# A change to a kernel

A Trainium2 kernel in raw Bass. Each change is traced through the code before it is run; then its result is given, and at the end why.

## The inputs

From the reference program:

~~~python
D_MODEL = 1024
BATCH = 1
SEQ = 512
DEPTH = 1
HEAD_DIM = 64
ROPE_THETA = 10000.0
RMS_EPS = 1e-6
NEG_INF = -1e30
Q_BLOCK = 64
A_HEADS = 8
IDX_HEADS = 8
IDX_DIM = 32
DSA_TOPK_MAX = 256
B_HEADS = 8
B_KV_HEADS = 2
B_GROUP = B_HEADS // B_KV_HEADS
CMP_LEN = 32
CMP_STRIDE = 16
CMP_HIDDEN = 128
SLC_LEN = 64
SLC_TOPN = 16
WINDOW = 512
N_GROUPS = 4
EXPERTS_PER_GROUP = 8
N_EXPERTS = N_GROUPS * EXPERTS_PER_GROUP
TOP_K_INNER = 2
D_EXPERT = 256
MOE_BLOCK = 256
IN_SPLITS = (A_HEADS * HEAD_DIM, HEAD_DIM, HEAD_DIM, IDX_HEADS * IDX_DIM, IDX_DIM, IDX_HEADS,
             B_HEADS * HEAD_DIM, 6 * B_KV_HEADS * HEAD_DIM, 3 * B_HEADS, D_MODEL, D_MODEL)
IN_WIDTH = sum(IN_SPLITS)
SPLIT_POINTS = tuple(int(v) for v in np.cumsum(IN_SPLITS)[:-1])
N_HEADS = 8
QK_NOPE_DIM = 128
QK_ROPE_DIM = 64
V_HEAD_DIM = 128
Q_LORA_RANK = 3 * D_MODEL // 8
KV_LORA_RANK = D_MODEL // 4
Q_BLOCK_2 = 128
CONV_CHANNELS = D_MODEL
CONV_WIDTH = 31
D_FF = 4 * D_MODEL
N_BRANCHES = 2
def setup_inputs(seed=0):
    out = dict(first_inputs(seed))
    for name, value in second_inputs(seed + 1).items():
        if name != "x":
            out[name + "_2"] = value
    for name, value in third_inputs(seed + 2).items():
        if name != "x":
            out[name + "_3"] = value
    return out
def setup_inputs(seed=0):
    import zlib
    import numpy as np
    out = dict(_drawn_inputs(seed))
    spreads = {}
    factors = {'b_group': 8.0, 'fox_bf_3': 4.84}
    for name, (base, spread) in spreads.items():
        noise = np.random.default_rng([zlib.crc32(name.encode()), seed]).standard_normal(out[name].shape)
        drawn = base * np.exp(spread * noise) if base else spread * noise
        out[name] = jnp.asarray(drawn.astype(out[name].dtype))
    for name, factor in factors.items():
        out[name] = (out[name] * factor).astype(out[name].dtype)
    return out
~~~

## The kernel

This version passes the check below. Parts that the changes do not touch are left out, as marked.

~~~python
from collections import deque
from contextlib import ExitStack
import numpy as np
import concourse.bass as bass
from concourse import mybir
ALU = mybir.AluOpType
ACT = mybir.ActivationFunctionType
F32 = mybir.dt.float32
F32R = mybir.dt.float32r
U32 = mybir.dt.uint32
I32 = mybir.dt.int32
AX = mybir.AxisListType.X
P = 128
L = 512
D = 1024
NT = 4
# ... lines 17 to 75 left out
        self.sem, self.n, self.at = sem, 0, {}
# ... lines 77 to 89 left out
        self.go, self.own, self.ends, self.name = engine, own, ends, name
        self.passed, self.last, self.tile = {}, None, 0
    def wait_ge(self, sem, val):
        if val and self.passed.get(sem, 0) < val:
            self.passed[sem] = val
            self.go.wait_ge(sem, val)
    def inc(self, signal, key=None, by=1):
        signal.n += by
        if key is not None:
            assert signal.at.get(key, signal.n) == signal.n, key
            signal.at[key] = signal.n
        self.last = (signal.sem, signal.n)
        return signal.sem, by
# ... lines 103 to 108 left out
        self.slot, self.pieces, self.before, self.freed, self.also = slot, pieces, before, None, []
class Norm:
    def __init__(self, tag, K, n, acc, ring, root, bank):
        self.tag, self.K, self.n, self.acc, self.ring, self.root, self.bank = tag, K, n, acc, ring, root, bank
    def square(self, k):
        return self.acc if k == 0 else self.ring[(k - 1) % len(self.ring)]
def build(nc, a, out):
    with ExitStack() as ctx:
# ... lines 117 to 124 left out
        KB = 1024
        RBASE = (nc.sbuf_base + 31) // 32 * 32
        sb("region", [P, 42 * KB + 8])
        def at(name, off, shape, dt=F32):
            return nc.alloc_sbuf_tensor_at(name, shape, dt, offset=RBASE + off)
        NSLOT = 4
        slots = [at(f"w{i}", 16 * KB * i, [P, 4096]) for i in range(NSLOT)]
# ... lines 132 to 136 left out
        pair = [(at(f"ws{i}h", o * KB, [P, 1024], F32R), at(f"ws{i}l", (o + 4) * KB, [P, 1024], F32R))
                for i, o in enumerate((48, 56, 160))]
        ps = [ctx.enter_context(nc.psum_tensor(f"ps{i}", [P, 512], F32)) for i in range(8)]
        tm = [sb(f"t{i}", [P, 512]) for i in range(8)]
# ... lines 141 to 143 left out
        col = sb("col", [P, 36])
# ... lines 145 to 160 left out
        mm, tp = signal("s_mm"), signal("s_tp")
        ev, hi, own_a = signal("s_ev"), signal("s_hi"), signal("s_act")
        dv, lo, own_v = signal("s_dv"), signal("s_lo"), signal("s_dve")
# ... lines 164 to 166 left out
        in_sw, in_z = signal("s_sw"), [signal("s_z0"), signal("s_z1")]
# ... lines 168 to 177 left out
        ident, ones = C("ident"), C("ones")
# ... lines 179 to 184 left out
        slabs, in_slot = [], {}
        def slab(slot, pieces):
            slabs.append(Slab(slot, pieces, in_slot.get(slot)))
            in_slot[slot] = len(slabs) - 1
            return len(slabs) - 1
        def columns(slot, w, cols, K=8):
            n = sum(m for _, m in cols)
            pieces, off = [], 0
            for c0, m in cols:
                pieces.append((slots[slot][:, 0:K * n].rearrange("p (k n) -> p k n", k=K)[:, :, off:off + m],
                               w[:, c0:c0 + m].rearrange("(k p) n -> p k n", p=P)))
                off += m
            s = slab(slot, pieces)
            return s, slots[slot][:, 0:K * n].rearrange("p (k n) -> p k n", k=K)
        def landed(s):
            return land[slabs[s].slot](s)
        tiles, in_pair, next_pair = [], {}, [0]
        def tile(s, v, K, ring=(0, 1, 2)):
            b = ring[next_pair[0] % len(ring)]
            next_pair[0] += 1
            tiles.append((s, v, K, b, in_pair.get(b)))
            in_pair[b] = len(tiles) - 1
        def stream(slot, w, cols, K=8, ring=(0, 1, 2)):
            s, v = columns(slot, w, cols, K)
            first = len(tiles)
            for c in range(0, sum(m for _, m in cols), P):
                tile(s, v[:, :, c:min(c + P, v.shape[2])], K, ring)
            slabs[s].freed = (lo, ("lo", len(tiles) - 1))
# ... lines 213 to 216 left out
        def act_hi(e, upto):
            while e.tile <= min(upto, e.tile_end):
                t = e.tile
                e.wait_ge(*landed(tiles[t][0]))
                if tiles[t][4] is not None:
                    e.wait_ge(*mm(("tile", tiles[t][4])))
                A_(e).activation(pair_of(t)[0], tiles[t][1], ACT.Copy).then_inc(*e.inc(hi, ("hi", t)))
                e.tile += 1
        def dve_lo(e, upto):
            while e.tile <= min(upto, e.tile_end):
                t = e.tile
                e.wait_ge(*hi(("hi", t)))
                p = pair_of(t)
                e.go.tensor_tensor(p[1], tiles[t][1], p[0].bitcast(F32), ALU.subtract).then_inc(*e.inc(lo, ("lo", t)))
                e.tile += 1
        def A_(e):
            return e.go
        def pe_tile(e, t, bank, src, arrived=None):
            e.wait_ge(*lo(("lo", t)))
            p, K = pair_of(t), tiles[t][2]
            for k in range(K):
                high, low = (s[k] if isinstance(s, list) else s[:, k, :] for s in src[0:2])
                if arrived is not None:
                    e.wait_ge(*arrived(k))
                e.go.matmul(bank, p[0][:, k, :], high, start=k == 0, stop=False)
                e.go.matmul(bank, p[0][:, k, :], low, start=False, stop=False)
                i = e.go.matmul(bank, p[1][:, k, :], high, start=False, stop=k == K - 1)
            i.then_inc(*e.inc(mm, ("tile", t)))
        def products(e, bank, pairs, key):
            n = len(pairs)
            for j, (lt, rt) in enumerate(pairs):
                i = e.go.matmul(bank, lt, rt, start=j == 0, stop=j == n - 1)
            i.then_inc(*e.inc(mm, key))
# ... lines 250 to 253 left out
        def pair_at(name, off):
            return (at(name + "_hi", off * KB, [P, 8, 512], F32R), at(name + "_lo", (off + 16) * KB, [P, 8, 512], F32R))
# ... lines 256 to 272 left out
        def act_root(e, N):
            e.wait_ge(*mm((N.tag, "sum")))
            e.wait_ge(*dv("eps"))
            e.go.activation(N.root, N.bank[:, 0:NT], ACT.Sqrt, bias=eps, scale=1.0 / N.n).then_inc(*e.inc(ev, (N.tag, "root")))
# ... lines 277 to 279 left out
        def pe_spread(e, N):
            e.wait_ge(*dv((N.tag, "recip")))
            items = []
# ... lines 283 to 299 left out
        def act_root_of(e, N):
            e.wait_ge(*dv((N.tag, "sum")))
            e.go.activation(N.root, N.root, ACT.Sqrt, bias=eps, scale=1.0 / N.n).then_inc(*e.inc(ev, (N.tag, "root")))
        def dve_row(e, N):
            e.wait_ge(*mm((N.tag, "row")))
# ... lines 305 to 308 left out
        def dve_angles(e, tag, w, pos, ang, kk):
            o = CCOL["invf"][0]
            e.go.tensor_scalar(ang, pos, con[:, o + w:o + w + 1], None, ALU.mult).then_inc(*e.inc(own_v))
            e.wait_ge(*e.last)
            for j, shift in ((0, 0.25), (1, 0.0)):
                dst = tabs[:, 2 * w + j, :]
                e.go.tensor_scalar(kk, ang, 1.0 / TWO, shift, ALU.mult, ALU.add).then_inc(*e.inc(own_v))
                e.wait_ge(*e.last)
                e.go.tensor_scalar(kk, kk, 12582912.0, 12582912.0, ALU.add, ALU.subtract).then_inc(*e.inc(own_v))
                e.wait_ge(*e.last)
                e.go.scalar_tensor_tensor(out=dst, in0=kk, scalar=-c1, in1=ang, op0=ALU.mult, op1=ALU.add).then_inc(*e.inc(own_v))
                e.wait_ge(*e.last)
                e.go.scalar_tensor_tensor(out=dst, in0=kk, scalar=-c2, in1=dst, op0=ALU.mult, op1=ALU.add).then_inc(*e.inc(own_v))
                e.wait_ge(*e.last)
                e.go.scalar_tensor_tensor(out=dst, in0=kk, scalar=-c3, in1=dst, op0=ALU.mult, op1=ALU.add).then_inc(*e.inc(own_v))
                e.wait_ge(*e.last)
                if shift:
                    e.go.tensor_scalar(dst, dst, float(np.pi / 2), None, ALU.add).then_inc(*e.inc(own_v))
                    e.wait_ge(*e.last)
                e.go.tensor_scalar(dst, dst, 3.1415925, -3.1415925, ALU.min, ALU.max).then_inc(*e.inc(dv, (tag, "ang", w, j)))
                e.wait_ge(*e.last)
        def act_sines(e, tag, w):
            for j in range(2):
                e.wait_ge(*dv((tag, "ang", w, j)))
                dst = tabs[:, 2 * w + j, :]
                e.go.activation(dst, dst, ACT.Sin).then_inc(*e.inc(ev, (tag, "sin", w, j)))
        cos64, sin64, cos32, sin32 = (tabs[:, j, :] for j in range(4))
        w1 = a["w_in"]
        room = Room(arena, ARENA)
# ... lines 338 to 341 left out
        kcr, vcr = room(512), room(512)
        ksl, kwi = room(512), room(512)
        vsl, vwi = room(4, 128), room(4, 128)
        kc, vc = room(2, 32), room(2, 64)
        room.top = 12288
        oaT, obT = room(4, 512), room(4, 512)
        otok = [room(512) for _ in range(4)]
# ... lines 349 to 383 stand in the diff
            for j in range(2):
                e.go.dma_start(x[:, 4 * j:4 * j + 4, :], a["xT"][512 * j:512 * j + 512, :].rearrange("(k p) n -> p k n", p=P)
                               ).then_inc(*e.inc(in_x[j], "x", 16))
            e.go.dma_start(con[:], a["consts"]).then_inc(*e.inc(in_con, "con", 16))
            src = a["positions"]
# ... lines 389 to 411 stand in the diff
                    e.go.activation(dst, b[:, 0:128], ACT.Copy).then_inc(*e.inc(own_a))
                    e.go.activation(gi[:, i, 24:32], b[:, 152:160], ACT.Copy).then_inc(*e.inc(own_a))
                    e.go.activation(gi[:, i, 0:24], b[:, 128:152], ACT.Sigmoid).then_inc(*e.inc(ev, ("p1", g)))
                elif g < 4 or kind == "both":
# ... lines 416 to 421 stand in the diff
                        for q in range(2):
                            e.go.dma_start(z2[which][0:64, q, :], raw[64 * q:64 * q + 64, :]).then_inc(*e.inc(in_z[which], None, 16))
# ... lines 424 to 430 stand in the diff
                dve_fold(e, n1, k)
            dve_recip(e, n1)
            dve_row(e, n1)
            e.wait_ge(*in_con("con"))
# ... lines 435 to 456 stand in the diff
                    e.wait_ge(*dv(("roped", r - 4)))
# ... lines 458 to 463 stand in the diff
            pe_spread(e, n1)
            def swap(g):
                r = nth[g]
                e.wait_ge(*ev(("p1", g)))
                if r >= 3:
                    e.wait_ge(*dv(("sw", r - 3)))
                else:
                    e.wait_ge(*dv(("h1", 7)))
# ... lines 472 to 491 stand in the diff
            v = Z[:, :, t:t + 1]
# ... lines 493 to 552 stand in the diff
                self.keys, self.on_dve, self.banks, self.other = keys, on_dve, banks, taken or {}
            def bank(self, key):
                return ps[self.banks[self.nth[key] % len(self.banks)]]
# ... lines 556 to 559 left out
            def free(self, key):
                j = self.nth[key] - len(self.banks)
                return self.taken(self.keys[j]) if j >= 0 else None
            def wait(self, e, key):
                if self.free(key) is not None:
                    e.wait_ge(*self.free(key))
            def pe(self, e, key, items):
                self.wait(e, key)
                turns(e, items, key)
            def take(self, e, key, dst, src):
                e.wait_ge(*tp(key))
                if self.on_dve(key):
                    e.go.tensor_copy(dst, src).then_inc(*e.inc(dv, ("take", key)))
                else:
                    e.go.activation(dst, src, ACT.Copy).then_inc(*e.inc(ev, ("take", key)))
# ... lines 575 to 590 left out
        def scores_at(t):
            i, s = t // PER + 1, t % PER
            return (i, s) if s < 8 and i < NT else None
        turn_at = {last_of[4 * i + br] + 7: (i, br == 3) for i in range(NT) for br in (2, 3)}
        fin_at = {last_of[q] + 4: q for q in last_of}
        score_keys, turn_keys, taken1, score_free = [], [], {}, {}
        for t in range(LAST):
# ... lines 598 to 603 left out
            if scores_at(t):
                i, hh = scores_at(t)
                turn_keys.append(("sc", 8 * (i - 1) + hh))
                taken1["sc", 8 * (i - 1) + hh] = (ev, ("relu", 8 * (i - 1) + hh))
            if t in turn_at:
                turn_keys.append(("turn", *turn_at[t]))
        for k_ in score_keys:
            taken1[k_] = (dv, ("mx", k_[1])) if k_[0] == "c" else (ev, ("exp", k_[1]))
# ... lines 612 to 622 stand in the diff
            m, s = divmod(t - GATE0, GSTEP)
            return (m, s) if 0 <= m < 16 else (None, None)
        def mask1(i):
            return cm(0) if i == 0 else work[i % 2][:, 0:P * (i + 1)]
        def parts1(u):
            kind, i, hh = u
            if kind == "d":
                return half(qa, 64 * (hh % 2), hh // 2), half(ka, 64 * (hh % 2))
            return half(qbr, 64 * (hh // 4), hh % 4), half(ksl if kind == "s" else kwi, 64 * (hh // 4))
        def vs1(u, j):
            kind, i, hh = u
            if kind == "d":
                return va[:, j, :]
            return (vsl if kind == "s" else vwi)[:, j, 64 * (hh // 4):64 * (hh // 4) + 64]
# ... lines 637 to 643 left out
        def sv_of(t):
            return tm[t % 4][:, 0:256].rearrange("p (h n) -> p h n", h=8)[:, :, 0:31]
# ... lines 646 to 651 stand in the diff
            def score(t):
                kind, i, hh = units1[t]
                n = P * (i + 1)
                if kind == "c":
                    for g in range(2):
                        key = ("c", t, g)
                        scores1.wait(e, key)
                        products_at(e, [(scores1.bank(key)[:, 32 * q:32 * q + 31], half(qbn, 64 * g, q)[:, P * i:P * i + P],
                                         half(kc, 64 * g, g)[:, 0:31]) for q in range(4)], ("s", t) if g else ("s0", t))
                else:
                    q_, k_ = parts1(units1[t])
                    scores1.wait(e, ("u", t))
                    products(e, scores1.bank(("u", t))[:, 0:n], [(q_[:, P * i:P * i + P], k_[:, 0:n])], ("s", t))
            for t in range(LAST):
                if t % 2 == 0:
                    for u in (t, t + 1):
# ... lines 668 to 681 stand in the diff
                        g.then_inc(*e.inc(mm, ("tile", gate_t[m])))
                if 0 <= t - 2 < NU:
                    u = t - 2
                    kind, i, hh = units1[u]
                    if kind == "c":
# ... lines 687 to 695 left out
                if sc:
# ... lines 697 to 700 left out
                    products(e, turns1.bank(key)[:, 0:n], [(qi[p0:p0 + 32, hh // 4, P * i:P * i + P], ki[p0:p0 + 32, 0:n])], key)
                if 0 <= t - 3 < NU:
                    u = t - 3
                    kind, i, hh = units1[u]
# ... lines 705 to 716 left out
                if t in turn_at:
                    i, w_ = turn_at[t]
                    e.wait_ge(*dv(("fin", 4 * i + (3 if w_ else 2))))
# ... lines 720 to 722 left out
        def take1(e, t, mine):
            if 0 <= t - 2 < NU:
                u = t - 2
                kind, i, hh = units1[u]
# ... lines 727 to 732 left out
            if t in turn_at:
                key = ("turn", *turn_at[t])
                i, w_ = turn_at[t]
                if turns1.on_dve(key) == mine:
                    turns1.take(e, key, (oaT if w_ else obT)[:, :, P * i:P * i + P], turns1.bank(key)[:].rearrange("p (c n) -> p c n", c=4))
        def att1_act(e):
            e.tile_end = gate_t[15]
            e.wait_ge(*dv(("roped", len(turned_) - 1)))
            for t in range(LAST):
                if t < NU:
                    kind, i, hh = units1[t]
# ... lines 744 to 747 left out
                    if kind == "c":
                        e.go.activation(sv_of(t), sv_of(t), ACT.Exp, scale=-1.0).then_inc(*e.inc(ev, ("exp", t)))
                    else:
                        e.go.activation(tm[t % 4][:, 0:n], scores1.bank(("u", t))[:, 0:n], ACT.Exp, bias=M[:, hh:hh + 1], scale=-1.0,
# ... lines 752 to 754 left out
                if sc:
                    i, hh = sc
                    k, n = 8 * (i - 1) + hh, P * (i + 1)
# ... lines 758 to 772 stand in the diff
                    if m + 2 < 16:
                        act_hi(e, gate_t[m + 2])
        def att1_dve(e):
            e.tile_end = gate_t[15]
            side = side0 = sel = None
            for t in range(LAST):
                if t < NU:
                    kind, i, hh = units1[t]
# ... lines 781 to 783 left out
                    if kind == "c":
# ... lines 785 to 793 left out
                        e.go.tensor_tensor(sv, sv, wide(M[:, 0:8], 31), ALU.subtract).then_inc(*e.inc(dv, ("mx2", t)))
# ... lines 795 to 802 left out
                if t < NU and ni < NT:
# ... lines 804 to 814 left out
                    elif st == 8:
                        e.wait_ge(*side)
                        e.go.tensor_tensor(acc[:, 0:n], acc[:, 0:n], cm(ni), ALU.subtract).then_inc(*e.inc(own_v))
# ... lines 818 to 823 left out
                if t < NU and t % PER == 0 and t // PER:
                    i = t // PER
                    n, acc = P * (i + 1), work[i % 2]
# ... lines 827 to 830 left out
                if 0 <= t - 1 < NU and units1[t - 1][0] == "c":
                    i = units1[t - 1][1]
                    M, S, R = sums(batch(t - 1))
                    sv = sv_of(t - 1)
                    e.wait_ge(*ev(("exp", t - 1)))
# ... lines 836 to 848 stand in the diff
                if t in fin_at:
                    q = fin_at[t]
# ... lines 851 to 865 left out
                    elif br == 3:
# ... lines 867 to 883 left out
                    slabs[sg].freed = (lo, ("lo", self.tiles[-1]))
# ... lines 885 to 895 left out
        def merge_act(e, M, ready=None, then=None):
            for m in range(8):
# ... lines 898 to 904 left out
                e.wait_ge(*mm(("tile", M.tiles[m])))
# ... lines 906 to 914 left out
        def merge_dve(e, M, then=None):
            for m in range(8):
# ... lines 917 to 922 left out
                g, b, dst = tm[m % 3][:], ps[3 + m % 3][:], M.dst[:, m, :]
# ... lines 924 to 933 left out
                if M.add:
                    e.wait_ge(*e.last)
                    e.go.tensor_tensor(dst, dst, g, ALU.add).then_inc(*e.inc(dv, (M.tag, "used", m)))
# ... lines 937 to 955 left out
        for j, (c, w_) in enumerate(((0, "w_br_a"), (0, "w_br_b"), (1, "w_br_a"), (1, "w_br_b"))):
# ... lines 957 to 971 left out
        def mixE_act(e):
            e.tile_end = E_END - 1
            act_hi(e, yE_t[1])
            for w_ in range(2):
                e.wait_ge(*tp(("turn", NT - 1, w_ == 0)))
            for w_ in range(2):
                for k in range(4):
                    e.wait_ge(*turns1.taken(("turn", NT - 1, w_ == 0)))
                    e.go.activation(brE[w_][0][k], brE[w_][2][:, k, :], ACT.Copy).then_inc(*e.inc(ev, ("brE", w_, k)))
# ... lines 981 to 983 left out
            def high(k):
                e.wait_ge(*dv(("mE", k)))
                e.wait_ge(*mm(("tile", gate_t[15])))
                e.go.activation(hpE[0][:, k, :], merged1[:, k, :], ACT.Copy).then_inc(*e.inc(ev, ("hpE2", k)))
# ... lines 988 to 1005 left out
        def mixE_dve(e):
            e.tile_end = E_END - 1
            for w_ in range(2):
                e.wait_ge(*tp(("turn", NT - 1, w_ == 1)))
# ... lines 1010 to 1014 left out
            for w_ in range(2):
                for k in range(4):
                    e.wait_ge(*ev(("brE", w_, k)))
                    e.go.tensor_tensor(brE[w_][1][k], brE[w_][2][:, k, :], brE[w_][0][k].bitcast(F32), ALU.subtract
                                       ).then_inc(*e.inc(dv, ("brE", w_, k)))
# ... lines 1020 to 1043 left out
        def mixE_pe(e):
            for w_ in (False, True):
                e.wait_ge(*turns1.taken(("turn", NT - 1, w_)))
            e.wait_ge(*dv(("fin", 15)))
            for j in range(16):
                w_ = j % 2
# ... lines 1050 to 1064 left out
        room = Room(arena, ARENA)
# ... lines 1066 to 1075 left out
        room.top = (room.top + 7) // 8 * 8
# ... lines 1077 to 1085 left out
        room.top = 19464
# ... lines 1087 to 1109 left out
        def route_pe(e):
            def row(j):
# ... lines 1112 to 1128 left out
            both = ohm.rearrange("p i n -> p (i n)")
# ... lines 1130 to 1295 left out
        def more_sp(e):
            for h_ in range(2 * NMAIN, 2 * NB):
# ... lines 1298 to 1300 left out
                for j, _ in moe_w[h_]:
                    s = slabs[j]
                    e.wait_ge(*slabs[s.before].freed[0](slabs[s.before].freed[1]))
                    dst, src = s.pieces[0]
# ... lines 1305 to 1472 left out
        room = Room(arena, ARENA)
# ... lines 1474 to 1477 left out
        room.top = ARENA - 2 * 542 - 248
# ... lines 1479 to 1498 left out
        slabs[s_kv].freed = (mm, ("vv", 7))
# ... lines 1500 to 1628 left out
        def dealt(t):
            for j, end in enumerate(fill_end):
                if t < end:
                    first = fill_end[j - 1] if j else 0
# ... lines 1633 to 1636 left out
        def fill_pe(e, upto):
            while e.fill < upto:
# ... lines 1639 to 1643 left out
                p, k, w_ = pair_of(fill_t[j]), r // 3, r % 3
# ... lines 1645 to 2032 left out
        room = Room(at("arena3", 112 * KB, [P, 12288]), 12288)
# ... lines 2034 to 2045 left out
        slabs[s].freed = (lo, ("lo", tG))
# ... lines 2047 to 2373 left out
        room.top = FOX
# ... lines 2375 to 2448 left out
        def fox_act(e):
            for t in range(-1, NF):
# ... lines 2451 to 2457 left out
                for q, hh in plan_f[t]:
# ... lines 2459 to 2462 left out
                    if q == "row":
                        e.wait_ge(*mm(("F", "row", hh)))
# ... lines 2465 to 2481 left out
        def fox_dve(e):
            def wt(t):
                if 0 <= t < 32:
                    hh, i = unit3[t]
                    n = P * (i + 1)
                    if i == 3:
                        e.wait_ge(*ev(("F", "ev", "row", hh)))
# ... lines 2489 to 2518 left out
        W = 528
# ... lines 2520 to 2548 left out
        def pool_act(e):
            for g in range(4):
                for q in range(4):
                    j, k = 4 * g + q, 2 * g + q - 2
                    act_hi(e, pool_t[g][q] + 2)
                    if q >= 2:
                        e.wait_ge(*mm(("tile", pool_t[g][q])))
                        e.wait_ge(*dv(("yP", k - 4)))
                        e.go.activation(tm[k % 4][:], ps[j % 3][:], ACT.Silu).then_inc(*e.inc(ev, ("pu", j)))
        def pool_dve(e):
# ... lines 2559 to 2567 left out
            for g in range(4):
                for m in range(2):
# ... lines 2570 to 2579 left out
                    dd, u, sw = dbuf[g % 2][m], psum_[0][:, 16:W], psum_[g + 1][:, 16:W]
# ... lines 2581 to 2585 left out
                    e.go.tensor_tensor(sw[:, 0:16], sw[:, 0:16], rc3[:, 16 * g:16 * g + 16], ALU.mult).then_inc(*e.inc(own_v))
                    e.wait_ge(*e.last)
                    e.go.tensor_tensor(dd[:, 0:16], sw[:, 0:16], u[:, 0:16], ALU.subtract).then_inc(*e.inc(dv, ("dd", g, m)))
# ... lines 2589 to 2593 left out
        def mix3_pe(e, n, banks):
            for w_ in banks:
                e.wait_ge(*w_)
            merge_pe(e, m3[n], hp3)
        def out3_act(e):
            e.wait_ge(*mm(("tile", m3[2].tiles[7])))
# ... lines 2600 to 2631 left out
        def load_slabs(e, upto):
            while e.tile < upto:
                s = slabs[e.tile]
                if s.before is not None:
                    e.wait_ge(*slabs[s.before].freed[0](slabs[s.before].freed[1]))
                for other, key in s.also:
                    e.wait_ge(*other(key))
                for j, (dst, src) in enumerate(s.pieces):
                    e.go.dma_start(dst, src).then_inc(*e.inc(land[s.slot], e.tile if j == len(s.pieces) - 1 else None, 16))
                e.tile += 1
        def sp_program(e):
# ... lines 2643 to 2649 left out
            for r in out_row:
                e.wait_ge(*r("row"))
# ... lines 2652 to 2659 left out
            load_slabs(e, SP_)
            pool_sp(e)
            load_slabs(e, len(slabs))
# ... lines 2663 to 2669 stand in the diff
            moe_pe(e, 0, NMAIN)
            if_more(e, lambda e: moe_pe(e, NMAIN, NB), [mm, tp])
            back_pe(e)
# ... lines 2673 to 2681 left out
            mix3_pe(e, 1, [dv(("take", ("F", "ot", 31)))])
            pool_pe(e)
            mix3_pe(e, 2, [ev(("pu", 15)), dv(("pu", 13)), dv(("yP", 7))])
# ... lines 2685 to 2691 stand in the diff
            moe_act(e, 0, NMAIN)
            if_more(e, lambda e: moe_act(e, NMAIN, NB), [ev])
# ... lines 2694 to 2728 left out
        def pool_program(e):
            for r in out_row:
                e.wait_ge(*r("row"))
# ... lines 2732 to 2794 left out
~~~

## The check

Each version is built for the chip and then run in the instruction-level simulator with its race detector on. The run must end, and the outputs must be finite and agree with the reference within bounds. A version can fail by a data race, a semaphore race, a deadlock, NaN or inf, wrong values, a read of memory that it has not written, or a refusal by the build. The simulator fills memory that was never written with NaN and refuses most reads of bytes that still belong to an earlier tile.

## Change 1, to the kernel above

~~~diff
--- before.py
+++ after.py
@@ -349,35 +349,55 @@
         work = [room(512) for _ in range(2)]
         mx8 = room(8)
         hid = room(2, 64)
-        pe_row = room(2, P)
         small_w = room(256)
         pe_b = room(2, 32)
         HP_A = 96
+        hpE = pair_at("hpa", 16)
+        pair.extend((at(f"wp{j}h", 80 * KB + 4 * 14336 + 8 * KB * j, [P, 1024], F32R),
+                     at(f"wp{j}l", 80 * KB + 4 * 14336 + 8 * KB * j + 4 * KB, [P, 1024], F32R)) for j in range(2))
         sA, wA = columns(0, w1, [(0, 512)])
-        sB, wB = columns(1, w1, [(512, 64), (512, 64), (576, 64), (640, 256)])
-        sC, wC = columns(2, w1, [(936 + 64 * m + 256 * g, 64) for m in range(4) for g in range(2)])
         sD, wD = columns(3, w1, [(1448, 512)])
-        sE, wE = columns(0, w1, [(1960, 280), (928, 8), (896, 32), (896, 32), (896, 32), (896, 32)])
+        cmp_v = [slots[0][:, 2048 * j:2048 * j + 2048].rearrange("p (t n) -> p t n", n=P) for j in range(2)]
+        sT = slab(0, [(v_, a[n_].rearrange("(t p) n -> p t n", p=P)) for v_, n_ in zip(cmp_v, ("w1_k", "w1_v"))])
+        sB, wB = columns(3, w1, [(512, 64), (512, 64), (576, 64), (640, 256)])
+        sC, wC = columns(0, w1, [(936 + 64 * m + 256 * g, 64) for m in range(4) for g in range(2)])
+        sE, wE = columns(3, w1, [(1960, 280), (928, 8), (896, 32), (896, 32), (896, 32), (896, 32)])
         first = [(sA, wA, P * m, P, None, "rope", qa[:, m, :]) for m in range(4)]
+        first += [(sD, wD, 0, P, None, "copy", kcr), (sD, wD, 128, P, None, "copy", vcr)]
+        first += [(sD, wD, 256, P, None, "rope", ksl)]
+        first += [(sD, wD, 384, P, i, "copy", vsl[:, i, :]) for i in range(NT)]
         first += [(sB, wB, 0, P, None, "rope", ka)]
         first += [(sB, wB, 192 + P * m, P, None, "rope32", qi[:, m, :]) for m in range(2)]
         first += [(sB, wB, 128, 64, i, "copy", va[:, i, :]) for i in range(NT)]
+        G_Q = len(first)
         first += [(sC, wC, P * m, P, None, "both", qbr[:, m, :]) for m in range(4)]
-        first += [(sD, wD, 0, P, None, "copy", kcr), (sD, wD, 128, P, None, "copy", vcr)]
-        first += [(sD, wD, 256, P, None, "rope", ksl)]
-        first += [(sD, wD, 384, P, i, "copy", vsl[:, i, :]) for i in range(NT)]
         first += [(sE, wE, 288, P, None, "rope32", ki), (sE, wE, 0, P, None, "rope", kwi)]
         first += [(sE, wE, 128, 160, i, "gates", vwi[:, i, :]) for i in range(NT)]
         NG = len(first)
-        G_KC, G_VC = 15, 16
+        G_KC, G_VC, G_VSL = 4, 5, 10
         turned_ = [g for g in range(NG) if first[g][5] in ("rope", "rope32", "both")]
         nth = {g: r for r, g in enumerate(turned_)}
-        for s_, w_ in ((sA, 3), (sB, 10), (sC, 14), (sD, 21), (sE, NG - 1)):
-            slabs[s_].freed = (mm, ("p1", w_))
+        split_t = {}
+        for g in range(1, NG):
+            if first[g][4] is None:
+                tile(first[g][0], first[g][1][:, :, first[g][2]:first[g][2] + P], 8, (3, 4))
+                split_t[g] = len(tiles) - 1
+        next_pair[0] = 0
+        def p1_done(g):
+            return (mm, ("tile", split_t[g])) if g in split_t else (mm, ("p1", g))
+        def p1_ahead(g):
+            if g < G_VSL:
+                return min(g + 1, split_t[6])
+            return max([t for g_, t in split_t.items() if g_ <= g], default=-1) + 2
+        for s_, w_ in ((sD, G_VSL), (sB, G_Q - 1), (sE, NG - 1)):
+            slabs[s_].freed = p1_done(w_)
+        slabs[sA].freed = (lo, ("lo", split_t[3]))
+        slabs[sC].freed = (lo, ("lo", split_t[G_Q + 3]))
+        slabs[sT].freed = (mm, ("taps", 1))
         n1 = Norm("n1", 8, D, tm[0], tm[1:3], roots[0], ps[7])
         posi1, posf1 = tm[4][:].bitcast(I32), tm[5]
         def raw_of(g):
-            m = g - 11
+            m = g - G_Q
             return qbn[:, m, :] if first[g][5] == "both" else tm[nth[g] % 4][:]
         def p1_sp(e):
             e.go.dma_start(vec[:], a["vecs"]).then_inc(*e.inc(in_con, "vec", 16))
@@ -389,23 +409,23 @@
             e.go.dma_start(posi1, bass.AP(tensor=src.tensor, offset=src.offset, ap=[[0, P], [1, 512]])
                            ).then_inc(*e.inc(in_pos, 1, 16))
         def p1_act(e):
+            e.tile_end = split_t[NG - 5]
             for k in range(8):
                 e.wait_ge(*in_x[k // 4]("x"))
                 act_square(e, n1, k, x[:, k, :])
             act_root(e, n1)
-            for w in range(2):
-                act_sines(e, "a1", w)
+            act_hi(e, 0)
+            for k in range(8):
+                e.wait_ge(*dv(("h1", k)))
+                e.go.activation(hpE[0][:, k, :], h[:, k, :], ACT.Copy).then_inc(*e.inc(ev, ("hpE", k)))
+            act_hi(e, 1)
             for g in range(NG):
-                kind, dst, b = first[g][5], first[g][6], ps[g % 5]
+                kind, dst, b = first[g][5], first[g][6], ps[g % 4]
                 if kind in ("rope", "rope32"):
-                    if nth[g] >= 4:
-                        e.wait_ge(*dv(("roped", nth[g] - 4)))
-                    else:
-                        e.wait_ge(*dv(("a1", "ang", 1, 1)))
+                    e.wait_ge(*dv(("roped", nth[g] - 4)))
+                if kind in ("rope", "rope32", "both"):
                     dst = raw_of(g)
-                elif kind == "both":
-                    dst = raw_of(g)
-                e.wait_ge(*mm(("p1", g)))
+                e.wait_ge(*p1_done(g)[0](p1_done(g)[1]))
                 n = first[g][3] if first[g][4] is not None else 512
                 if kind == "gates":
                     i = first[g][4]
@@ -416,6 +436,9 @@
                     e.go.activation(dst, b[:, 0:n], ACT.Copy, scale=-0.125).then_inc(*e.inc(ev, ("p1", g)))
                 else:
                     e.go.activation(dst, b[:, 0:n], ACT.Copy).then_inc(*e.inc(ev, ("p1", g)))
+                act_hi(e, p1_ahead(g))
+                if g == 2:
+                    act_sines(e, "a1", 0)
                 if g == G_VC:
                     for which, (raw, gr) in enumerate(((kcr, G_KC), (vcr, G_VC))):
                         e.wait_ge(*ev(("p1", gr)))
@@ -424,7 +447,13 @@
                             e.go.dma_start(z2[which][64:128, q, 0:511], raw[64 * q:64 * q + 64, 1:512]
                                            ).then_inc(*e.inc(in_z[which], ("z", q), 16))
                     e.last = ev(("p1", g))
+                if g == G_VSL:
+                    act_sines(e, "a1", 1)
+                    cmp_hidden_act(e)
+                if g == G_VSL + 1:
+                    cmp_act(e)
         def p1_dve(e):
+            e.tile_end = split_t[NG - 5]
             e.go.memset(eps, 1e-6).then_inc(*e.inc(dv, "eps"))
             e.wait_ge(*in_x[0]("x"))
             for k in range(1, 8):
@@ -435,22 +464,23 @@
             for k in range(8):
                 e.go.scalar_tensor_tensor(out=h[:, k, :], in0=x[:, k, :], scalar=vcol("norm_mix", k), in1=n1.bank[:],
                                           op0=ALU.mult, op1=ALU.mult).then_inc(*e.inc(dv, ("h1", k)))
+            dve_lo(e, 0)
+            for k in range(8):
+                e.wait_ge(*ev(("hpE", k)))
+                e.go.tensor_tensor(hpE[1][:, k, :], h[:, k, :], hpE[0][:, k, :].bitcast(F32), ALU.subtract
+                                   ).then_inc(*e.inc(dv, ("hpE", k)))
+            dve_lo(e, 1)
             e.wait_ge(*in_pos(1))
             e.go.tensor_copy(posf1[:], posi1).then_inc(*e.inc(own_v))
             e.wait_ge(*e.last)
-            for w in range(2):
-                if w:
-                    e.wait_ge(*e.last)
-                dve_angles(e, "a1", w, posf1[:], tm[6][:], tm[7][:])
-            for g in turned_:
+            dve_angles(e, "a1", 0, posf1[:], work[0], work[1])
+            def rope(g):
                 r, dst = nth[g], first[g][6]
-                cos, sin = (cos32, sin32) if first[g][5] == "rope32" else (cos64, sin64)
-                w = 1 if first[g][5] == "rope32" else 0
+                narrow = first[g][5] == "rope32"
+                cos, sin = (cos32, sin32) if narrow else (cos64, sin64)
                 s = tm[6 + r % 2]
-                e.wait_ge(*ev(("a1", "sin", w, 1)))
+                e.wait_ge(*ev(("a1", "sin", 1 if narrow else 0, 1)))
                 e.wait_ge(*mm(("sw", r)))
-                if r < 2:
-                    e.wait_ge(*dv(("a1", "ang", 1, 1)))
                 e.go.tensor_tensor(s[:], ps[5 + r % 3][:], sin, ALU.mult).then_inc(*e.inc(dv, ("sw", r)))
                 c = tm[r % 4][:]
                 if first[g][5] == "both" and r >= 4:
@@ -458,6 +488,13 @@
                 e.go.tensor_tensor(c, raw_of(g), cos, ALU.mult).then_inc(*e.inc(own_v))
                 e.wait_ge(*e.last)
                 e.go.tensor_tensor(dst, c, s[:], ALU.add).then_inc(*e.inc(dv, ("roped", r)))
+            for g in range(NG):
+                if g + 1 < NG:
+                    dve_lo(e, p1_ahead(g + 1))
+                if g in nth:
+                    rope(g)
+                if g == 6:
+                    dve_angles(e, "a1", 1, posf1[:], work[0], work[1])
         def p1_pe(e):
             e.wait_ge(*in_con("con"))
             pe_sum(e, n1)
@@ -472,20 +509,25 @@
                 products(e, ps[5 + r % 3][:], [(sw32 if first[g][5] == "rope32" else sw64, raw_of(g))], ("sw", r))
             for g in range(NG):
                 s, w, c, n, i, _, _ = first[g]
-                e.wait_ge(*landed(s))
-                if g >= 5:
-                    e.wait_ge(*ev(("p1", g - 5)))
-                if g == 0:
+                if g >= 4:
+                    e.wait_ge(*ev(("p1", g - 4)))
+                if g in split_t:
+                    pe_tile(e, split_t[g], ps[g % 4][:], hpE, (lambda k: dv(("hpE", k))) if g == 1 else None)
+                else:
+                    e.wait_ge(*landed(s))
                     for k in range(8):
                         e.wait_ge(*dv(("h1", k)))
-                        j = e.go.matmul(ps[0][:], w[:, k, c:c + n], h[:, k, :], start=k == 0, stop=k == 7)
-                    j.then_inc(*e.inc(mm, ("p1", 0)))
-                elif i is None:
-                    products(e, ps[g % 5][:], [(w[:, k, c:c + n], h[:, k, :]) for k in range(8)], ("p1", g))
-                else:
-                    products(e, ps[g % 5][:, 0:n], [(h[:, k, P * i:P * i + P], w[:, k, c:c + n]) for k in range(8)], ("p1", g))
+                        if i is None:
+                            j = e.go.matmul(ps[g % 4][:], w[:, k, c:c + n], h[:, k, :], start=k == 0, stop=k == 7)
+                        else:
+                            j = e.go.matmul(ps[g % 4][:, 0:n], h[:, k, P * i:P * i + P], w[:, k, c:c + n], start=k == 0, stop=k == 7)
+                    j.then_inc(*e.inc(mm, ("p1", g)))
                 if g - 1 in nth:
                     swap(g - 1)
+                if g == G_VSL:
+                    cmp_taps_pe(e)
+                if g == G_VSL + 1:
+                    cmp_pe(e)
             if NG - 1 in nth:
                 swap(NG - 1)
         def taps(Z, t):
@@ -493,60 +535,45 @@
             return bass.AP(tensor=v.tensor, offset=v.offset, ap=[v.ap[0], [512, 2], [16, 31]])
         z2 = [oaT.rearrange("p a b -> p (a b)")[:, 1024 * j:1024 * j + 1024].rearrange("p (g n) -> p g n", g=2)
               for j in range(2)]
-        cmp_w = []
-        for which, wname in enumerate(("w1_k", "w1_v")):
-            v = slots[1 + which][:, 0:2048].rearrange("p (t n) -> p t n", n=P)
-            cmp_w.append((slab(1 + which, [(v, a[wname].rearrange("(t p) n -> p t n", p=P))]), v))
-            slabs[cmp_w[-1][0]].freed = (mm, ("taps", which))
         def cmp_sp(e):
             e.go.dma_start(small_w[:, 0:64], a["w2_k"]).then_inc(*e.inc(in_sw, None, 16))
             e.go.dma_start(small_w[:, 64:128], a["w2_k"]).then_inc(*e.inc(in_sw, None, 16))
             e.go.dma_start(small_w[:, 128:192], a["w2_v"]).then_inc(*e.inc(in_sw, None, 16))
             e.go.dma_start(small_w[:, 192:208], a["pe_kT"]).then_inc(*e.inc(in_sw, None, 16))
             e.go.dma_start(small_w[:, 208:224], a["pe_vT"]).then_inc(*e.inc(in_sw, "sw", 16))
+        def cmp_taps_pe(e):
+            e.wait_ge(*in_sw("sw"))
+            e.wait_ge(*landed(sT))
+            for which in range(2):
+                e.wait_ge(*in_z[which](("z", 1)))
+                b = ps[4][:, 64 * which:64 * which + 63]
+                for t in range(16):
+                    e.go.matmul(b[:, 0:62], cmp_v[which][:, t, :], taps(z2[which], 2 * t), start=t == 0, stop=False)
+                    i = e.go.matmul(b[:, 62:63], cmp_v[which][:, t, :], small_w[:, 192 + 16 * which + t:193 + 16 * which + t],
+                                    start=False, stop=t == 15)
+                i.then_inc(*e.inc(mm, ("taps", which)))
+        def compressed(which, g):
+            return ps[4][:, 128 + 32 * g:159 + 32 * g] if which == 0 else ps[4][0:31, 192 + 64 * g:256 + 64 * g]
         def cmp_pe(e):
-            e.wait_ge(*in_sw("sw"))
-            for b in range(5):
-                e.wait_ge(*ev(("p1", NG - 5 + b)))
-            e.wait_ge(*dv(("roped", len(turned_) - 1)))
-            for which in range(2):
-                s, wv = cmp_w[which]
-                e.wait_ge(*landed(s))
-                products(e, ps[3 * which][0:1, 0:128], [(small_w[:, 192 + 16 * which + t:193 + 16 * which + t], wv[:, t, :])
-                                                        for t in range(16)], ("row", which))
-                e.wait_ge(*in_z[which](("z", 1)))
-                products(e, ps[3 * which + 1][:, 0:62], [(wv[:, t, :], taps(z2[which], 2 * t)) for t in range(16)],
-                         ("taps", which))
-            for which in range(2):
-                e.wait_ge(*ev(("row", which)))
-                products(e, ps[3 * which + 2][:, 0:1], [(pe_row[0:1, which, :], ones[0:1, 0:1])], ("col", which))
             for which in range(2):
                 e.wait_ge(*ev(("hid", which)))
                 for g in range(2):
                     hg = hid[:, which, 31 * g:31 * g + 31]
-                    b = ps[6 + g] if which == 0 else ps[g]
-                    if which == 0:
-                        products(e, b[:, 0:31], [(small_w[:, 0:128], hg)], ("cmp", which, g))
-                    else:
-                        products(e, b[0:31, 0:64], [(hg, small_w[:, 128:192])], ("cmp", which, g))
+                    lt, rt = (small_w[:, 0:128], hg) if which == 0 else (hg, small_w[:, 128:192])
+                    products(e, compressed(which, g), [(lt, rt)], ("cmp", which, g))
+        def cmp_hidden_act(e):
+            for which in range(2):
+                e.wait_ge(*mm(("taps", which)))
+                e.go.activation(pe_b[:, which, 0:1], ps[4][:, 64 * which + 62:64 * which + 63], ACT.Copy).then_inc(*e.inc(own_a))
+                e.wait_ge(*e.last)
+                e.go.activation(hid[:, which, 0:62], ps[4][:, 64 * which:64 * which + 62], ACT.Silu, bias=pe_b[:, which, 0:1]
+                                ).then_inc(*e.inc(ev, ("hid", which)))
         def cmp_act(e):
-            for which in range(2):
-                e.wait_ge(*mm(("row", which)))
-                e.go.activation(pe_row[0:1, which, :], ps[3 * which][0:1, 0:128], ACT.Copy).then_inc(*e.inc(ev, ("row", which)))
-            for which in range(2):
-                e.wait_ge(*mm(("col", which)))
-                e.go.activation(pe_b[:, which, 0:1], ps[3 * which + 2][:, 0:1], ACT.Copy).then_inc(*e.inc(own_a))
-                e.wait_ge(*e.last)
-                e.go.activation(hid[:, which, 0:62], ps[3 * which + 1][:, 0:62], ACT.Silu, bias=pe_b[:, which, 0:1]
-                                ).then_inc(*e.inc(ev, ("hid", which)))
             for which in range(2):
                 for g in range(2):
                     e.wait_ge(*mm(("cmp", which, g)))
-                    b = ps[6 + g] if which == 0 else ps[g]
-                    if which == 0:
-                        e.go.activation(kc[:, g, 0:31], b[:, 0:31], ACT.Copy).then_inc(*e.inc(ev, ("cmp", which, g)))
-                    else:
-                        e.go.activation(vc[0:31, g, :], b[0:31, 0:64], ACT.Copy).then_inc(*e.inc(ev, ("cmp", which, g)))
+                    dst = kc[:, g, 0:31] if which == 0 else vc[0:31, g, :]
+                    e.go.activation(dst, compressed(which, g), ACT.Copy).then_inc(*e.inc(ev, ("cmp", which, g)))
         class Turns:
             def __init__(self, keys, on_dve, banks=(2, 3), taken=None):
                 self.nth = {k: j for j, k in enumerate(keys)}
@@ -612,11 +639,10 @@
         dve1 = {k_: k_[0] == "t" and k_[1] % 4 == 1 for k_ in turn_keys}
         scores1 = Turns(score_keys, None, (0, 1, 2), taken1)
         turns1 = Turns(turn_keys, lambda k: dve1[k], (3, 4), taken1)
-        hpE = pair_at("hpa", 16)
         G0 = len(slabs)
         gate_t = [t for c in range(8) for t in stream(4 + c % 2, w1, [(2240 + 256 * c, 256)], ring=(0, 1))]
         for j in (0, 1):
-            slabs[tiles[gate_t[2 * j]][0]].also.append((mm, ("p1", NG - 1)))
+            slabs[tiles[gate_t[2 * j]][0]].also.append(slabs[sC].freed)
         gates1 = ([h[:, m, :] for m in range(8)] + [kcr, vcr] + [tabs[:, j, :] for j in range(4)] + [qi[:, j, :] for j in range(2)])
         GATE0, GSTEP = 5, 6
         def gate_of(t):
@@ -646,6 +672,9 @@
         def pt1(t, c):
             return (tm[4 + t % 2], tm[7])[c]
         def att1_pe(e):
+            for g in range(NG - 4, NG):
+                e.wait_ge(*ev(("p1", g)))
+            e.wait_ge(*dv(("roped", len(turned_) - 1)))
             for which in range(2):
                 for g in range(2):
                     e.wait_ge(*ev(("cmp", which, g)))
@@ -668,14 +697,12 @@
                         if u < NU:
                             score(u)
                 m, s = gate_of(t)
-                if m is not None and s < 5:
+                if m is not None and s in (0, 2, 4):
                     if s == 0:
                         e.wait_ge(*lo(("lo", gate_t[m])))
                         e.wait_ge(*ev(("gate", m - 1)))
-                        for k in range(8):
-                            e.wait_ge(*dv(("hpE", k)))
                     p = pair_of(gate_t[m])
-                    for j in range(5 * s, min(5 * s + 5, 24)):
+                    for j in range(4 * s, 4 * s + 8):
                         k, w_ = divmod(j, 3)
                         g = e.go.matmul(ps[7][:], p[w_ // 2][:, k, :], hpE[w_ % 2][:, k, :], start=j == 0, stop=j == 23)
                     if s == 4:
@@ -758,15 +785,11 @@
                     e.wait_ge(*mm(("sc", k)))
                     e.wait_ge(*dv(("acc", k - 1)))
                     e.go.activation(tm[6][:, 0:n], turns1.bank(("sc", k))[:, 0:n], ACT.Relu).then_inc(*e.inc(ev, ("relu", k)))
-                if t < 4:
-                    for k in (2 * t, 2 * t + 1):
-                        e.go.activation(hpE[0][:, k, :], h[:, k, :], ACT.Copy).then_inc(*e.inc(ev, ("hpE", k)))
-                    if t in (1, 2):
-                        act_hi(e, gate_t[t - 1])
+                if t in (1, 2):
+                    act_hi(e, gate_t[t - 1])
                 m, s = gate_of(t)
                 if m is not None and s == 4:
                     e.wait_ge(*mm(("tile", gate_t[m])))
-                    e.wait_ge(*dv(("hpE", 7)))
                     if m >= 14:
                         e.wait_ge(*mm(("sc", 23)))
                     e.go.activation(gates1[m], ps[7][:], ACT.Copy).then_inc(*e.inc(ev, ("gate", m)))
@@ -836,13 +859,8 @@
                     e.go.tensor_reduce(S[:, 0:8], sv, AX, ALU.add).then_inc(*e.inc(dv, ("sum", 4 * i)))
                     e.wait_ge(*e.last)
                     e.go.tensor_tensor(sv, sv, bc("cmp1", i, 8), ALU.mult).then_inc(*e.inc(dv, ("post", i)))
-                if t < 4:
-                    for k in (2 * t, 2 * t + 1):
-                        e.wait_ge(*ev(("hpE", k)))
-                        e.go.tensor_tensor(hpE[1][:, k, :], h[:, k, :], hpE[0][:, k, :].bitcast(F32), ALU.subtract
-                                           ).then_inc(*e.inc(dv, ("hpE", k)))
-                    if t in (1, 2):
-                        dve_lo(e, gate_t[t - 1])
+                if t in (1, 2):
+                    dve_lo(e, gate_t[t - 1])
                 m, s = gate_of(t)
                 if m is not None and s == 5 and m + 2 < 16:
                     dve_lo(e, gate_t[m + 2])
@@ -2663,7 +2681,6 @@
             out_sp(e)
         def pe_program(e):
             p1_pe(e)
-            cmp_pe(e)
             att1_pe(e)
             mixE_pe(e)
             route_pe(e)
@@ -2685,7 +2702,6 @@
             out3_pe(e)
         def act_program(e):
             p1_act(e)
-            cmp_act(e)
             att1_act(e)
             mixE_act(e)
             route_act(e)
~~~

### Trace

1. Hunks in order.
- 349: `pe_row` goes. `hpE` moves up. `pair[3]`, `pair[4]` are added at 80·1024+57344 = 136 KB. Slabs are reordered: sA, sT, sC on slot 0; sD, sB, sE on slot 3. `first` is reordered; `G_KC, G_VC, G_VSL = 4, 5, 10`; `split_t`, `p1_done`, `p1_ahead` and new `freed` keys.
- 389: `p1_act` writes `hpE[0]`, calls `act_hi`, uses bank `ps[g % 4]`, and waits `dv(("roped", nth[g] - 4))` unguarded.
- 416, 424: sines and cmp work move into the ACT loop.
- 435, 458: `p1_dve` writes `hpE[1]`, calls `dve_lo`, runs angles in `work[0]`, `work[1]`, ropes inside a g loop.
- 472: `p1_pe` uses `pe_tile`, four banks, cmp calls at g = 10, 11.
- 493: cmp work moves wholly into `ps[4]`.
- 612: gate slabs wait on sC's release.
- 646 to 836: `att1_pe` gains entry waits; gate matmuls are regrouped; `hpE` splitting leaves att1.
- 2663, 2685: `cmp_pe`, `cmp_act` calls removed.

2. Indices. g 0-3 sA rope; 4 kcr; 5 vcr; 6 ksl; 7-10 vsl; 11 ka; 12, 13 qi; 14-17 va; G_Q = 18; 18-21 both; 22 ki; 23 kwi; 24-27 gates; NG = 28. `split_t`: g1→0, 2→1, 3→2, 4→3, 5→4, 6→5, 11→6, 12→7, 13→8, 18..21→9..12, 22→13, 23→14; `tile_end` = 14. `nth`: 0-3→0-3, 6→4, 11→5, 12→6, 13→7, 18-21→8-11, 22→12, 23→13. `p1_ahead`: g+1 capped at 5 below 10; 7 at g10; 8, 9, 10 at g11, 12, 13; 11 at g18; 14 (capped) from g21.

3. Negative key. `dv(("roped", -4))` is asked for g = 0. The signal lookup is left out; `wait_ge` skips a zero value, and `ev(("gate", m - 1))` at m = 0 is a printed key that no increment ever makes, so a missing key yields no wait. The first raw write is `tm[0]`, after `mm(("p1", 0))`, which follows all `h1`; the norm's use of `tm[0:3]` ended earlier through root and recip.

4. Layout. `hpE` covers 16-48 KB, that is slots 1 and 2, which no first-phase slab now uses. The new pairs cover 136-152 KB. If the arena starts at 80 KB, word 14336 is where `obT` starts (12288 + 2048), and 4096 words cover `obT` and `otok`; `z2` sits in `oaT` below, `work` above. Those tensors are written only in att1, whose PE entry follows every pair read in PE order. The arena base and slots 4, 5 are left out.

5. Is slot 3 overwritten under a split read? sD is freed at `("p1", 10)`, after tiles 3-5 whose matmuls waited on `lo`. sB is freed at `("p1", 17)`, after tiles 6-8. sA's `lo 2` follows `hi 2`, which waited `mm(("tile", 0))`, later than the g0 matmul on slot 0. All three close.

6. Deadlock through slabs? ACT after g9 stops at tile 5; after g10 it wants tiles 6, 7, needing sB, freed by `("p1", 10)`, already passed. That `act_hi` precedes `cmp_hidden_act`; tile 6 waits `("tile", 4)`, done. PE at g10 runs taps, needing sT (after `lo 2`) and the z DMAs from g5. PE g11 needs `lo 6`: DVE at its g9 calls `dve_lo(p1_ahead(10) = 7)`, needing `hi 7`, issued after g10. ACT after g13 wants tiles 9, 10: sC needs `("taps", 1)`, done; tile 10 waits `("tile", 8)`, done. ACT after g20 wants tile 13: sE freed at g17. No cycle.

7. Deadlock between ropes and `dve_lo`. DVE at g calls `dve_lo(p1_ahead(g+1))` before `rope(g)`, so it needs ACT past copy g+1. That copy waits roped `nth[g+1] - 4` and PE g+1, whose tile `lo` came earlier. g0: `hi 2` after ACT g1, PE g1 needs `lo 0` and `hpE`; `rope(0)` needs sines issued after ACT g2, PE g2 needs `lo 1`; `hi 3` there waits tile 1. PE `swap(3)` after g4 waits `("sw", 0)`, from DVE g0. ACT g6 waits roped 0. g12: `dve_lo(10)` needs ACT g13, waiting roped 3, done. DVE g6 produces angles 1 after `dve_lo(5)` and `rope(6)`; swap(6) follows PE g7. ACT needs them at g10. All resolve.

8. `ps[4]` accumulation. The Trainium skill, "PSUM — Partial Sum Buffer", says a start clears the written bits of the whole bank and a later matmul without start overwrites where the bit is clear. The t = 0 taps matmul starts; column 62 at t = 0 finds its bit clear and overwrites; later trips add. Which = 1 starts only after which = 0 finished; data in columns 0-62 remain. The values are right.

9. `ps[4]` readers against writers. `cmp_hidden_act` which = 0 waits only `mm(("taps", 0))`, then reads `ps[4][:, 62:63]` and `ps[4][:, 0:62]`. PE meanwhile goes straight into which = 1, waiting only `in_z[1]`, writing `ps[4][:, 64:127]` with 32 matmuls. No ACT signal stands between. ACT reaches this point after `act_hi(7)` (needing sB's load, begun after `("p1", 10)`) and `act_sines`, none of which follows `("taps", 1)` in any semaphore chain: tile waits reach only tile 5. So an ACT read and PE writes on one bank, all quadrants, are unordered. The same page states that disjoint columns of one bank × quadrant still collide. Before the change, which 0 and 1 used banks 0-2 and 3-5.

10. The same in cmp. `cmp_pe` which = 0 waits `("hid", 0)` and writes columns 128-190, while ACT next reads columns 126 and 64-125 for which = 1. Does anything else order it? PE g11 precedes and needs `lo 6` and `ev(("p1", 7))`, both before hidden. Unordered again, and likely overlapping in time: PE wakes on `hid 0` just as ACT starts which = 1. In `cmp_act`, ACT reads `compressed(0, 0)` after `("cmp", 0, 0)`, but has already waited... only `("tile", 6)` and, in `act_hi(8)`, the same tile 6, both before `cmp_pe`; PE's later writes `(0, 1)`, `(1, 0)`, `(1, 1)` to the bank remain unordered with that read. In the old code each of these four outputs had its own bank.

11. Remaining places. `work[0]`, `work[1]` are reused by the second `dve_angles` after `wait_ge(*e.last)` closed the first. The first rope read of `tm[6]` and write no longer meet the angles. `posi1`/`posf1` in `tm[4]`, `tm[5]` are untouched by raws (`tm[0:4]`). Gate matmuls: s = 0, 2, 4 give j 0-7, 8-15, 16-23, complete, with the increment at s = 4. The dropped `hpE` waits: PE passed them at g1; `gates1` overwriting `h` follows gate matmuls that come after every PE read of `h`, and DVE's `h` reads precede `hpE 7`. `next_pair[0] = 0` restores the gate ring. `att1_pe` waits ACT g24-27, the last rope and the cmp copies before reusing banks 0-4. Whether slots 4, 5 overlap something still live when sC is freed is left out.

12. Weighing. No cycle appears, values are consistent, and no build rule is visibly broken. The fault found is bank `ps[4]` shared between TensorE writes and ScalarE reads with no ordering, in three places (steps 9, 10), missing on every schedule. The bytes are disjoint, so the forecast depends on the bank being the unit guarded, which the check lists. The forecast is a PSUM bank conflict, first at the taps/hidden stage.

Verdict before the run: it fails with a data race (chance of passing: 24 in 100).

### Result

The version failed with a data race.

~~~text
PsumBankConflict: PSUM bank conflict (core 0): Activation READ(ps4) and the earlier PE WRITE(ps4) both use PSUM bank 4, partitions 0-31, and nothing orders them: the earlier instruction is PE instruction #238 and engine Activation is only synchronized with PE instructions through #229.
Prior Instruction I-1149 :  PE Matmult out=[dt.float32@ps4_set+64:[[512, 128], [1, 62]]] in=[dt.float32@arena_76_set+13320:[[20480, 128], [512, 2], [16, 31]], dt.float32@w0_49_set+2560:[[4096, 128], [1, 128]]] start_tensor_calc=False stop_tensor_calc=False tile_size=(128, 128) tile_position=(0, 0) 
Current Instruction I-13403 : ACT Activation wait:S[s_mm]>=19 out=[dt.float32@arena_76_set+19848:[[20480, 128], [1, 1]]] in=[dt.float32@ps4_set+62:[[512, 128], [1, 1]], 0, 1, 0] func=ActivationFunctionType.Copy  update:S[s_act]++1
~~~

## Trying a fix

Steps 9 and 10 found this. Activation's `pe_b` read of `ps4+62` waits `s_mm` 19 and knows PE through #229; PE #238 writes `ps4+64` for which = 1, t = 4. All three waits around bank 4 must cover the other engine's whole stage.

~~~diff
--- before.py
+++ after.py
@@ -557,5 +557,5 @@
         def cmp_pe(e):
             for which in range(2):
-                e.wait_ge(*ev(("hid", which)))
+                e.wait_ge(*ev(("hid", 1)))
                 for g in range(2):
                     hg = hid[:, which, 31 * g:31 * g + 31]
@@ -564,5 +564,5 @@
         def cmp_hidden_act(e):
             for which in range(2):
-                e.wait_ge(*mm(("taps", which)))
+                e.wait_ge(*mm(("taps", 1)))
                 e.go.activation(pe_b[:, which, 0:1], ps[4][:, 64 * which + 62:64 * which + 63], ACT.Copy).then_inc(*e.inc(own_a))
                 e.wait_ge(*e.last)
@@ -572,5 +572,5 @@
             for which in range(2):
                 for g in range(2):
-                    e.wait_ge(*mm(("cmp", which, g)))
+                    e.wait_ge(*mm(("cmp", 1, 1)))
                     dst = kc[:, g, 0:31] if which == 0 else vc[0:31, g, :]
                     e.go.activation(dst, compressed(which, g), ACT.Copy).then_inc(*e.inc(ev, ("cmp", which, g)))
~~~

Bank 4 now passes whole between the engines: all taps, both hidden reads, all four compressed products, then the copies. No cycle arises: taps need only z DMAs issued after g = 5, and `hid` 1 precedes PE's compressed products. `att1_pe` already waits for every copy before reusing the bank. What remains is a second fault in the reordered slabs, or in the left-out slots 4 and 5, that the early stop hid; the printed layout makes that the lesser risk. Chance of passing: 77 in 100.

The patched version passed the check.

The run confirms that the three waits remove the conflict and that no deadlock follows; no run tested any of the three alone, and the patched version was not run on a chip. It cures the fault by ordering, giving up overlap of the first hidden stage with the second taps. The forecast's "taps need only z DMAs issued after g = 5" is false: `cmp_taps_pe` also waits for `in_sw` and `landed(sT)`.

## Why change 1 failed

The message and the Trainium skill, "PSUM — Partial Sum Buffer", give the rule: two engines on one bank × quadrant must be ordered, even on disjoint columns. Before the change, waits per `which` (and per output in `cmp_act`) were enough because the two taps stages had separate banks and each of the four compressed outputs had its own bank.

A chip is exposed too: when the accesses overlap, the page gives `PSUM_COLLISION`, status 1004, and mostly wrong data for the reader.

The trace in hindsight. Step 9 decided it. Step 10's sharings went unreported; the patched version orders each.

Step 5: "sD is freed at `("p1", 10)`, after tiles 3-5" holds: tiles 3-5 belong to g4-g6, whose matmuls wait on `lo` and precede g10 in PE order. Step 10: "each of these four outputs had its own bank" holds (`ps[6]`, `ps[7]`, `ps[0]`, `ps[1]`).

Step 6 has two slips. ACT asks for tile 9 after g12, not g13, since `p1_ahead(12)` is 9. The slab freed at g17 is sB, which lets sE load, just as `("p1", 10)` frees sD for sB; sE itself is freed at g27. Its conclusion that there is no cycle stands.

Step 12 says that the check lists the bank as the unit guarded. The printed check names only a data race; the bank rule comes from the skill page and the message.

Steps 3, 4 and 11 rested on left-out lines: the key lookup, the arena base, slots 4 and 5. The patched version keeps them unchanged and passes, which settles them for the simulator.

To carry over. When a change packs results that had separate PSUM banks into columns of one bank, check that semaphores order each ScalarE or VectorE access with every access of another engine to that bank × quadrant, in one direction or the other. A read of finished columns may come between two matmuls into the bank if it waits for the earlier one and the later one waits for it. A wait on the producer of the same columns is not enough while another matmul into the bank × quadrant can still run.
